# A change to a kernel

A Trainium2 kernel in Tile. Each change is traced through the code before it is run; then its result is given, and at the end why.

## The inputs

From the reference program:

~~~python
D_MODEL = 1024
BATCH = 1
SEQ = 512
DEPTH = 1
CHUNK = 64
N_META = 16
Q_BLOCK = 128
EPS = 1e-6
GLA_HEADS = 4
GLA_DK = 64
GLA_DV = 128
GLA_GATE_RANK = 16
GLA_TAU = 16.0
GLA_QK = GLA_HEADS * GLA_DK
GLA_VW = GLA_HEADS * GLA_DV
MLA_HEADS = 4
MLA_Q_RANK = 256
MLA_KV_RANK = 128
MLA_NOPE = 128
MLA_ROPE = 64
MLA_V = 128
MLA_OUT = MLA_HEADS * MLA_V
ROPE_BASE = 10000.0
D_MIX = GLA_VW + MLA_OUT
IN_WIDTHS = (GLA_QK, GLA_QK, GLA_VW, GLA_VW, GLA_GATE_RANK, MLA_Q_RANK, MLA_KV_RANK, MLA_ROPE)
D_IN = sum(IN_WIDTHS)
N_GROUPS = 8
EXPERTS_PER_GROUP = 8
N_EXPERTS = N_GROUPS * EXPERTS_PER_GROUP
TOP_K = 2
D_EXPERT = 512
MOE_BLOCK = 128
HG_HEADS = 8
HG_DK = 64
HG_DV = 64
HG_WIDTH = HG_HEADS * HG_DK
CONV_WIDTH = 512
CONV_K = 3
N_BRANCH = 2
PEER_HEADS = 8
PEER_NKEYS = 128
PEER_N = PEER_NKEYS * PEER_NKEYS
PEER_QDIM = 256
PEER_HALF = PEER_QDIM // 2
PEER_TOPK = 16
PEER_BLOCK = 128
IN_SPLITS = [HG_WIDTH] * 4 + [CONV_WIDTH] * 3 + [N_BRANCH * D_MODEL]
def setup_inputs(seed=0):
    out = dict(first_inputs(seed))
    for name, value in second_inputs(seed + 1).items():
        if name != "x":
            out[name + "_2"] = value
    return out
def setup_inputs(seed=0):
    import zlib
    import numpy as np
    out = dict(_drawn_inputs(seed))
    spreads = {}
    factors = {'mla_q_norm': 4.65,
     'mla_kv_norm': 3.791,
     'router_group_b': 11.61,
     'router_expert_b': 12.656,
     'hg_lb_logits_2': 4.142,
     'hg_out_norm_g_2': 12.171,
     'norm_final_g_2': 23.859,
     'gla_b_a': 3.236,
     'gla_out_norm': 6.238,
     'ffn_norm': 3.574,
     'norm_ffn_g_2': 10.805}
    for name, (base, spread) in spreads.items():
        noise = np.random.default_rng([zlib.crc32(name.encode()), seed]).standard_normal(out[name].shape)
        drawn = base * np.exp(spread * noise) if base else spread * noise
        out[name] = __import__('jax').numpy.asarray(drawn.astype(out[name].dtype))
    for name, factor in factors.items():
        out[name] = (out[name] * factor).astype(out[name].dtype)
    return out
~~~

## The kernel

This version passes the check below. Parts that the changes do not touch are left out, as marked.

~~~python
import math
from contextlib import ExitStack
from itertools import chain
import numpy as np
import concourse.bass as bass
import concourse.tile as tile
from concourse import mybir
from concourse._compat import with_exitstack
FT = mybir.dt.float32
FR = mybir.dt.float32r
BF = mybir.dt.bfloat16
F16 = mybir.dt.float16
I32 = mybir.dt.int32
U32 = mybir.dt.uint32
I8 = mybir.dt.int8
AF = mybir.ActivationFunctionType
OP = mybir.AluOpType
AX = mybir.AxisListType
PS = bass.MemoryType.PSUM
D = 1024
T = 512
NM = 16
L = T + NM
# ... lines 24 to 31 left out
VOFF = {}
# ... lines 33 to 40 left out
def split(k, pool, src, shape, tag, bufs, tags=None):
    nc = k.nc
    th, tl = tags or (tag + "h", tag + "l")
    hi = pool.tile(shape, FR, name=tag + "h", tag=th, bufs=bufs)
    lo = pool.tile(shape, FR, name=tag + "l", tag=tl, bufs=bufs)
    nc.scalar.activation(hi, src, AF.Copy)
    nc.vector.tensor_tensor(lo, src, hi.bitcast(FT), op=OP.subtract)
    return hi, lo
def mm3(k, outs, wh, wl, xh, xl, first=True, last=True):
    nc = k.nc
    kc = wh.shape[1]
    for c in range(kc):
        for n, (w, x) in enumerate(((wh, xh), (wh, xl), (wl, xh))):
            for o, s in outs:
                nc.tensor.matmul(o, w[:, c, :], x[:, c, s], start=first and c == 0 and n == 0,
                                 stop=last and c == kc - 1 and n == 2)
def phase_a(k):
    tc, nc, I = k.tc, k.nc, k.I
    hT = k.hT
    X0 = slice(NM, L)
    halves = (slice(0, HL), slice(HL, L))
    with ExitStack() as ctx:
        sb = ctx.enter_context(tc.tile_pool(name="a_sb", bufs=1, reuse_waits="tile"))
        wk = ctx.enter_context(tc.tile_pool(name="a_wk", bufs=2, reuse_waits="tile"))
        pools = ctx.enter_context(ExitStack())
        ps = pools.enter_context(tc.tile_pool(name="a_ps", bufs=2, reuse_waits="tile", space=PS))
        def pm(n=1, parts=128):
            if n == 1:
                t = ps.tile([128, 512], FT, name="mm", tag="mm", bufs=4)
            else:
                t = ps.tile([128, 2, 512], FT, name="uu", tag="uu", bufs=2)
            return t
        gain = lambda n, c: k.vecs[:, VOFF[n] + c:VOFF[n] + c + 1]
        xg = [sb.tile([128, 8, L], FR, name=f"xg{i}", tag="big", bufs=2) for i in range(2)]
        xh, xl = xg
        rstd = sb.tile([128, L], FT, name="rstd")
# ... lines 77 to 101 left out
        sq = wk.tile([128, L], FT, name="sums", tag="t528", bufs=5)
# ... lines 103 to 116 left out
        def evac(dst, p, s=None):
# ... lines 118 to 127 left out
        def unit512(w, c0, dst, uu=False):
# ... lines 129 to 154 left out
        nc.scalar.activation(e, e, AF.Exp, scale=-1.0)
# ... lines 156 to 175 left out
            el = wk.tile([128, L], FT, name="el", tag="t528", bufs=5)
# ... lines 177 to 300 left out
        wh, wl = split(k, wk, wkv[:, :, 512:], [128, 1, 512], "w8", 2)
# ... lines 302 to 328 left out
        t = wk.tile([128, L], FT, name="ts", tag="t528", bufs=5)
# ... lines 330 to 342 left out
        scale = 192.0 ** -0.5
        def mla_scores(h, j):
            a, c = h % 2, h // 2
            rows = slice(64 * a, 64 * a + 64)
# ... lines 347 to 350 left out
            for n, (i, a0, a1) in enumerate(parts):
                nc.tensor.matmul(p[:, i, :a1 - a0], qn[:, h, q], kn[:, h, a0:a1], start=True, stop=False,
                                 skip_group_check=True)
# ... lines 354 to 356 left out
            nc.tensor.matmul(p[:, i, a1 - a0 - 64:a1 - a0], mrow, nrow, start=False, stop=True,
                             skip_group_check=True)
            np_ = len(parts)
            w_ = parts[0][2]
            src = p[:, :np_, :w_]
# ... lines 362 to 386 left out
        def gla_out(u):
            o = slice(128 * u, 128 * u + 128)
            wh, wl = (wk.tile([128, 4, 128], FR, name=f"wo{n}", tag=f"w8{n}", bufs=2) for n in "hl")
# ... lines 390 to 397 left out
        steps = [(h, j) for h in range(4) for j in range(4)]
        ahead, Ps = 2, {}
        GA, GO = {1: 3}, [2, 4, 6, 8, 10, 12, 14, 16]
        for i in range(len(steps) + ahead):
# ... lines 402 to 408 left out
            if i >= ahead:
                h, j = steps[i - ahead]
                if j == 0:
                    po = ps.tile([128, 512], FT, name="mm", tag="mm", bufs=4)
# ... lines 413 to 418 left out
        ps8 = ctx.enter_context(tc.tile_pool(name="a_ps8", bufs=1, reuse_waits="tile", space=PS))
        po = [ps8.tile([128, 512], FT, name=f"po{u}") for u in range(8)]
        for c in range(4):
            if c % 2 == 0:
                w = k.load(I["w_out"][2 + c // 2], [128, 2, 1024])
            wh, wl = split(k, wk, w[:, c % 2], [128, 1024], "w8", 2)
# ... lines 425 to 435 left out
def col_sums(k, out, xs, t0s=(0, 128, 256, 384)):
    for j, t0 in enumerate(t0s):
# ... lines 438 to 442 left out
def col_rsqrt(k, pool, v, tag, out=None):
    nc = k.nc
    tt, ts = nc.vector.tensor_tensor, nc.vector.tensor_scalar
# ... lines 446 to 448 left out
    tt(t, y, y, op=OP.mult)
    tt(t, t, v, op=OP.mult)
# ... lines 451 to 453 left out
    k.behind = a.ins, b.ins
# ... lines 455 to 459 left out
def phase_b(k):
    tc, nc, I = k.tc, k.nc, k.I
    G, E = 16, 64
    gain = lambda n, c: k.vecs[:, VOFF[n] + c:VOFF[n] + c + 1]
    hx = k.hT[:, :, NM:]
    with ExitStack() as ctx:
        sb = ctx.enter_context(tc.tile_pool(name="b_sb", bufs=1, reuse_waits="tile"))
        wk = ctx.enter_context(tc.tile_pool(name="b_wk", bufs=2, reuse_waits="tile"))
        ps = ctx.enter_context(tc.tile_pool(name="b_ps", bufs=1, reuse_waits="tile", space=PS))
        k.ring2 = (ctx.enter_context(tc.tile_pool(name="b_ring", bufs=10, reuse_waits="tile")), 10)
        def pm(tag="m", bufs=2):
            return ps.tile([128, 512], FT, name="p" + tag, tag=tag, bufs=bufs)
# ... lines 472 to 485 left out
        tt, ts, stt = nc.vector.tensor_tensor, nc.vector.tensor_scalar, nc.vector.scalar_tensor_tensor
        act = nc.scalar.activation
        gb = k.vecs[:, VOFF["ffn_norm"]:VOFF["ffn_norm"] + 8, None].to_broadcast([128, 8, 72])
        tt(wr, wr, gb, op=OP.mult)
        sums = pm("g", 1)
# ... lines 491 to 503 left out
        rstd = col_rsqrt(k, sb, v, "rs")
        u3 = [sb.tile([128, 4, D], BF, name=f"u{n}") for n in range(3)]
        def rows(c4):
# ... lines 507 to 523 left out
        gl, el = lt[:, :, 0:8], lt[:, :, 8:72]
# ... lines 525 to 527 left out
        t8 = sb.tile([128, 4, 8], FT, name="t8")
        io8 = iof[:, None, 0:8].to_broadcast([128, 4, 8])
        io64 = iof[:, None, 0:64].to_broadcast([128, 4, 64])
        nc.vector.tensor_reduce(col(0), gl, axis=AX.X, op=OP.max)
        tt(t8, gl, bc(col(0), 8), op=OP.is_equal)
        stt(t8, t8, -64.0, io8, op0=OP.mult, op1=OP.add)
        nc.vector.tensor_reduce(col(1), t8, axis=AX.X, op=OP.min)
        ts(col(1), col(1), 64.0, None, op0=OP.add)
        t9 = sb.tile([128, 4, 8], FT, name="t9")
        tt(t9, io8, bc(col(1), 8), op=OP.not_equal)
# ... lines 538 to 547 left out
        o1 = sb.tile([128, 4, 64], FT, name="o1")
# ... lines 549 to 552 left out
        tt(mask, o1, o2, op=OP.add)
# ... lines 554 to 566 left out
        behind = []
        def gather(g, place=place, late=False):
            sg = wk.tile([128, 4, 4, 32], BF, name="sg", bufs=2)
            for j in range(4):
                behind.append(tt(sg[:, j], place[:, j, 4 * g:4 * g + 4, None].to_broadcast([128, 4, 32]), io32,
                                 op=OP.is_equal).ins)
            xs = wk.tile([128, 8, 128], FT, name="xs", bufs=2)
            def part(c4):
                p = pm("x", 2)
                for c in range(4):
                    o = slice(512 * c4 + 128 * c, 512 * c4 + 128 * c + 128)
                    for j in range(4):
                        for n, u in enumerate(u3):
                            nc.tensor.matmul(p[:, 128 * c:128 * c + 128], u[:, j, o], sg[:, j],
                                             start=j == 0 and n == 0, stop=j == 3 and n == 2)
                for c in range(4):
                    act(xs[:, 4 * c4 + c], p[:, 128 * c:128 * c + 128], AF.Copy, scale=gain("ffn_norm", 4 * c4 + c))
            def finish():
                part(1)
                pa = pm("m", 2)
                for j in range(4):
                    nc.tensor.matmul(pa[:, 0:17], sg[:, j], aux[:, j, g], start=j == 0, stop=j == 3)
                ga = wk.tile([128, 4], FT, name="ga", bufs=2)
                t = wk.tile([128, 17], FT, name="gt", bufs=2)
                nc.vector.tensor_copy(t, pa[:, 0:17])
                t3 = t[:, 0:12].rearrange("p (a b) -> p a b", a=3)
                stt(t3, t3, 1.0, k.blk4[:, None, :].to_broadcast([128, 3, 4]), op0=OP.mult, op1=OP.mult,
                    accum_out=ga[:, 0:1])
                tt(ga[:, 2:4], t[:, 12:15:2], t[:, 13:16:2], op=OP.add)
                tt(ga[:, 1:2], ga[:, 3:4], t[:, 16:17], op=OP.add)
                st = flat("st", FR)
                ts(st, io1, ga[:, 2:3], None, op0=OP.is_equal)
                return ga, st
            part(0)
            return xs, finish if late else finish()
        def experts(g, nxt, after=None, which=None, early=()):
            xs, fin = nxt
# ... lines 604 to 613 left out
            ga, st = fin
# ... lines 615 to 621 left out
            ht = flat("ht").rearrange("p (a b) -> p a b", a=4)
            act(ht, p.rearrange("p (a b) -> p a b", a=4), AF.Copy)
            pd = [pm("x", 2) for _ in range(2)]
            for half in range(2):
                ws = [k.load(I["expert_down"][4 * g + e, half], [128, 2, 1024], which) for e in range(4)]
                for f in range(2):
                    for n in range(2):
                        for e in range(4):
                            s = slice(32 * e, 32 * e + 32)
                            nc.tensor.matmul(pd[n][s], ht[:, 2 * half + f, s], ws[e][:, f, 512 * n:512 * n + 512],
                                             start=half == 0 and f == 0, stop=half == 1 and f == 1,
                                             skip_group_check=True)
# ... lines 634 to 646 left out
        with tc.issue_after(behind[-1]):
# ... lines 648 to 661 left out
            rp = sb.tile([128, 3, 4], BF, name="rp")
# ... lines 663 to 686 left out
        _, vals = nc.values_load_multi_w_load_instructions(
# ... lines 688 to 698 left out
def phase_c(k):
    tc, nc, I = k.tc, k.nc, k.I
    gain = lambda n, c: k.vecs[:, VOFF[n] + c:VOFF[n] + c + 1]
    tt, ts, stt = nc.vector.tensor_tensor, nc.vector.tensor_scalar, nc.vector.scalar_tensor_tensor
    act = nc.scalar.activation
    hx = k.hT[:, :, NM:]
    with ExitStack() as ctx:
        sb = ctx.enter_context(tc.tile_pool(name="c_sb", bufs=1, reuse_waits="tile"))
        wk = ctx.enter_context(tc.tile_pool(name="c_wk", bufs=2, reuse_waits="tile"))
        ps = ctx.enter_context(tc.tile_pool(name="c_ps", bufs=1, reuse_waits="tile", space=PS))
        k.ring2 = (ctx.enter_context(tc.tile_pool(name="c_ring", bufs=2, reuse_waits="tile")), 2)
        hg = ctx.enter_context(ExitStack())
        hp = hg.enter_context(tc.tile_pool(name="c_hg", bufs=2, reuse_waits="tile"))
        def pm(tag="m", bufs=4):
            return ps.tile([128, 512], FT, name="p" + tag, tag=tag, bufs=4)
        def tmp(name, shape=(128, T), dt=FT):
            return wk.tile(list(shape), dt, name=name, tag="t", bufs=7)
        xh, xl = [sb.tile([128, 8, T], FR, name=f"xg{i}", tag="big", bufs=2) for i in range(2)]
        gg = sb.tile([128, 2, 8], FT, name="gg")
# ... lines 718 to 720 left out
        sums = [pm("h") for _ in range(2)]
# ... lines 722 to 766 left out
        pieces = {}
        def unit(name, i):
# ... lines 769 to 774 left out
            wh, wl = split(k, wk, w[:, :, o:o + 128], [128, 8, 128], "w8", 2)
# ... lines 776 to 780 left out
        for c in range(8):
            if c % 4 == 0:
                w = k.load(I["w2_v"][c // 4], [128, 4, 512])
            if c % 2 == 0:
                wh, wl = split(k, wk, w[:, c % 4:c % 4 + 2], [128, 2, 512], "w8", 2)
# ... lines 786 to 829 left out
        acc = hp.tile([128, 8, 128], FT, name="acc", bufs=1)
# ... lines 831 to 834 left out
        def hg_core(i, z):
# ... lines 836 to 867 left out
            def scores(n, kx, m, t0, d=None):
                w = lambda t: t.rearrange("p (x y) -> p x y", y=2 * m)[:, :, t0:t0 + m]
                qx = qxs[n % 2]
# ... lines 871 to 900 left out
            po = pm("h", 4)
# ... lines 902 to 925 left out
        hg.close()
        mp = ctx.enter_context(tc.tile_pool(name="c_mp", bufs=1, reuse_waits="tile"))
        ah, al, bh, bl = (mp.tile([128, 4, T], FR, name=n) for n in ("ah", "al", "bh", "bl"))
        m = mp.tile([128, 8, T], FT, name="m")
        for y, h, l in ((ya, ah, al), (yb, bh, bl)):
            for i in range(4):
                act(h[:, i], y[:, i], AF.Copy)
                tt(l[:, i], y[:, i], h[:, i].bitcast(FT), op=OP.subtract)
        def branch(name, u, h, l):
            if u % 4 == 0:
                pieces[name] = k.load(I["w2_" + name][u // 4], [128, 4, 512])
            o = 128 * (u % 4)
            wh, wl = split(k, wk, pieces[name][:, :, o:o + 128], [128, 4, 128], "w8", 2)
            p = pm("h", 4)
            mm3(k, [(p, slice(0, T))], wh, wl, h, l)
            return p
        gates = []
        for u in range(8 + 1):
            if u < 8:
                gates.append([tmp("ga"), tmp("gb")])
                for t, n in zip(gates[u], ("ga", "gb")):
                    tt(t, unit(n, u), r12[:, 0], op=OP.mult)
                    act(t, t, AF.Sigmoid)
            if u >= 1:
                v = u - 1
                ga, gb = gates[v]
                tt(m[:, v], branch("wa", v, ah, al), ga, op=OP.mult)
                tt(gb, branch("wb", v, bh, bl), gb, op=OP.mult)
                tt(m[:, v], m[:, v], gb, op=OP.add)
        mh, ml = [sb.tile([128, 8, T], FR, name=f"m{i}", tag="big", bufs=2) for i in range(2)]
        for u in range(8):
            act(mh[:, u], m[:, u], AF.Copy)
            tt(ml[:, u], m[:, u], mh[:, u].bitcast(FT), op=OP.subtract)
        sums = pm("h")
        for u in range(8):
            if u % 2 == 0:
                w = k.load(I["w2_out"][u // 2], [128, 8, 256])
            o = 128 * (u % 2)
            wh, wl = split(k, wk, w[:, :, o:o + 128], [128, 8, 128], "w8", 2)
            p = pm()
            mm3(k, [(p, slice(0, T))], wh, wl, mh, ml)
            tt(hx[:, u], hx[:, u], p, op=OP.add)
            sq = tmp("sq")
            act(sq, hx[:, u], AF.Square)
            group_sums(k, sums, u, sq)
        sq = tmp("sums")
        nc.vector.tensor_copy(sq, sums)
        pt = pm("h")
        group_cols(k, sq, pt)
        ts(k.rcol[:, 0], pt[:, 0:4], 1.0 / D, EPS, op0=OP.mult, op1=OP.add)
        k.rstd = col_rsqrt(k, sb, k.rcol[:, 0], "rd", k.rcol[:, 1])
    k.ring2 = (None, 0)
def phase_d(k):
    tc, nc, I = k.tc, k.nc, k.I
    gain = lambda n, c: k.vecs[:, VOFF[n] + c:VOFF[n] + c + 1]
# ... lines 981 to 1043 stand in the diff
            r = ep.tile([128, 128], FT, name="rep", tag="rep", bufs=2)[:, :n]
# ... lines 1045 to 1071 stand in the diff
            for o, a0, a1, nb in ((0, 0, 4, 16), (64, 4, 16, 4)):
                sh = [128, 8, a1 - a0, nb]
                tt(cand[:, :, o:o + (a1 - a0) * nb].rearrange("p h (a b) -> p h a b", b=nb),
                   tv[0][:, j, :, a0:a1, None].to_broadcast(sh), tv[1][:, j, :, None, 0:nb].to_broadcast(sh), op=OP.add)
            for h in range(8):
                top16(top[:, h], cand[:, h], pos[:, h], 112)
                if h % 3 == 2:
                    yield
            sm = ep.tile([128, 8], FT, name="sm", bufs=2)
            smb = sm[:, :, None].to_broadcast([128, 8, 16])
            nc.vector.tensor_copy(sm, top[:, :, 0])
            tt(top, top, smb, op=OP.subtract)
            act(top, top, AF.Exp)
            nc.vector.tensor_reduce(sm, top, axis=AX.X, op=OP.add)
            nc.vector.reciprocal(sm, sm)
            tt(top, top, smb, op=OP.mult)
            px = ep.tile([128, 4, 128], U32, name="px", bufs=1)
            pf = pos.rearrange("p h k -> p (h k)")
            ts(px[:, 0], pf, 4, None, op0=OP.logical_shift_right)
            ts(px[:, 1], pf, 15, None, op0=OP.bitwise_and)
            ts(px[:, 2], pf, 2, None, op0=OP.logical_shift_right)
            ts(px[:, 3], pf, 3, None, op0=OP.bitwise_and)
            pxf = ep.tile([128, 4, 128], F16, name="pxf", bufs=1)
            nc.vector.tensor_copy(pxf, px)
            ts(pxf[:, 2], pxf[:, 2], -12.0, None, op0=OP.add)
            pm64 = ep.tile([128, 128], I8, name="pm64", bufs=1)
            ts(pm64, pxf[:, 0], 3.5, None, op0=OP.is_gt)
            for n in range(2):
                nc.vector.copy_predicated(pxf[:, n], pm64, pxf[:, 2 + n])
            res = ep.tile([128, 2, 128], FT, name="res", bufs=2)
            yield
            for side in range(2):
                act(tie.rearrange("p n (h k) -> p n h k", h=8),
                    ti[side][:, j].rearrange("p h n -> p n h")[:, :, :, None].to_broadcast([128, 16, 8, 16]), AF.Copy)
                tt(eq, pxf[:, side, None, :].to_broadcast([128, 16, 128]), ion, op=OP.is_equal)
                tt(eq, eq, tie, op=OP.mult)
                for n in (8, 4, 2):
                    tt(eq[:, 0:n], eq[:, 0:n], eq[:, n:2 * n], op=OP.add)
# ... lines 1110 to 1125 stand in the diff
                act(g, p[:, 256:384], AF.Copy, scale=2.0 ** 15)
                gh = ep.tile([128, 128], F16, name="gh", bufs=1)
                nc.vector.tensor_copy(gh, g)
# ... lines 1129 to 1275 stand in the diff
                act(y[:, h[i]], out[j][i], AF.Square, accum_out=ss[:, i:i + 1])
            tt(ss[:, 2:3], ss[:, 0:1], ss[:, 1:2], op=OP.add)
            act(ss[:, 2:3], ss[:, 2:3], AF.Sqrt, scale=1.0 / D, bias=k.eps)
            nc.vector.reciprocal(ss[:, 3:4], ss[:, 2:3])
            for i, q in enumerate((nc.sync, nc.scalar)):
                stt(y[:, h[i]], out[j][i], ss[:, 3:4], gain_row[:, h[i]], op0=OP.mult, op1=OP.mult)
                q.dma_start(k.out[128 * j:128 * j + 128, h[i]], y[:, h[i]])
@with_exitstack
def body(ctx, tc, I, out):
    nc = tc.nc
    k = K()
    k.tc, k.nc, k.I, k.out = tc, nc, I, out
    cp = ctx.enter_context(tc.tile_pool(name="consts", bufs=1))
    rg = ctx.enter_context(tc.tile_pool(name="ring", bufs=RING))
    k.ring2, k.nload = (None, 0), 0
    def load(src, shape, which=None):
        three = len(src.shape) == 3
        pool, n2 = k.ring2
        k.nload += 1
        pool = rg if which == 1 or which is None and k.nload % (RING + n2) >= n2 else pool
        t = pool.tile([128, 2048], FT, name="w", tag="w")
        n = math.prod(shape[1:])
        v = t[:, :n]
        v3 = v.rearrange("p (a b) -> p a b", a=shape[1]) if len(shape) == 3 else v
# ... lines 1300 to 1306 stand in the diff
        nc.sync.dma_start(k.hT[:, 2 * i:2 * i + 2], I["h0T"][:, 2 * i:2 * i + 2])
    cst = cp.tile([128, len(CONSTS), 128], FT, name="cst")
    nc.scalar.dma_start(cst, I["consts"])
    k.ident, k.ones, k.cmask, k.before, blk4, k.ones64 = (cst[:, i] for i in range(len(CONSTS)))
    k.blk4, k.pick = blk4[:, 0:4], blk4[:, 4:5]
    k.rcol = cp.tile([128, 2, 4], FT, name="rcol")
    k.eps = cp.tile([128, 1], FT, name="eps")
    nc.gpsimd.memset(k.eps, EPS)
    phase_a(k)
    phase_b(k)
    phase_c(k)
    phase_d(k)
def _fm(w):
    kk, n = w.shape
    return w.reshape(kk // 128, 128, n).transpose(1, 0, 2)
def _pieces(w, n=256):
    return np.ascontiguousarray(np.stack([_fm(w[:, i:i + n]).reshape(128, -1) for i in range(0, w.shape[1], n)]))
def _kpieces(w, kc=2):
    n = w.shape[1]
    return np.ascontiguousarray(w.reshape(-1, kc, 128, n).transpose(0, 2, 1, 3).reshape(-1, 128, kc * n))
def layout(inp):
    g = lambda n: np.asarray(inp[n])
    A = {}
    h0 = np.concatenate([g("meta_tokens"), g("x")[0]], axis=0)
    A["h0T"] = np.ascontiguousarray(_fm(h0.T))
    cols = []
    rb = np.concatenate([g("router_group_b")[0], g("router_expert_b")[0]])
# ... lines 1334 to 1337 left out
    for n, w in _VECS:
        v = vec[n] if n in vec else g(n).reshape(-1)
        cols.append(v.reshape(w, 128).T)
    A["vecs"] = np.ascontiguousarray(np.concatenate(cols, axis=1))
    idx = np.arange(128)
    con = {"ident": np.eye(128), "ones": np.ones((128, 128)),
           "before": idx[:, None] < idx[None, :],
           "blk4": np.where(idx[None, :] < 4, idx[:, None] // 32 == idx[None, :], idx[:, None] % 32 == 0),
           "ones64": idx[:, None] // 64 == idx[None, :] // 64,
           "chunk_causal": (idx[:, None] // 64 == idx[None, :] // 64) & (idx[:, None] <= idx[None, :])}
    A["consts"] = np.ascontiguousarray(np.stack([con[n].astype(np.float32) for n in CONSTS], axis=1))
    inv = np.float32(10000.0) ** (-np.arange(0, 64, 2, dtype=np.float32) / np.float32(64))
    ang = np.arange(L, dtype=np.float32)[:, None] * inv[None, :]
    c, s = np.cos(ang).T, np.sin(ang).T
    A["rope"] = np.ascontiguousarray(
        np.stack([np.concatenate([c, c, c, c]), np.concatenate([-s, s, -s, s])], axis=1).astype(np.float32))
    w = g("w_in")[0]
    q, kk, v, r, al, ql, kvl, kr = np.split(w, np.cumsum([256, 256, 512, 512, 16, 256, 128]), axis=1)
    flat = lambda a: np.ascontiguousarray(_fm(a).reshape(128, -1))
    A["w_in0"] = flat(np.concatenate([kvl, kr, al], axis=1))
# ... lines 1358 to 1363 left out
    sw = np.concatenate([ro[:, :, 32:], ro[:, :, :32]], axis=2)
    A["w_qb"] = flat(np.concatenate([nope.reshape(256, 512), ro.reshape(256, 256), sw.reshape(256, 256)], axis=1))
# ... lines 1366 to 1375 left out
    A["level_masks"] = np.ascontiguousarray(np.stack(
        [(s_ == t_)[:, 0::2], ((s_ == t_) | (s_ + 1 == t_))[:, 1::2]]
        + [((s_ // (2 * m) == t_ // (2 * m)) & (s_ % (2 * m) < m))[:, idx % (2 * m) >= m] for m in LEVELS[1:]],
        axis=1).astype(np.float32))
# ... lines 1380 to 1400 left out
    arrays, I = {}, {}
    for n, a in layout(inputs).items():
        arrays["in_" + n] = a
        I[n] = nc.dram_tensor("in_" + n, a.shape, mybir.dt.from_np(a.dtype), kind="ExternalInput").ap()
# ... lines 1405 to 1409 left out
~~~

## The check

Each version is built for the chip and then run in the instruction-level simulator with its race detector on. The run must end, and the outputs must be finite and agree with the reference within bounds. A version can fail by a data race, a semaphore race, a deadlock, NaN or inf, wrong values, a read of memory that it has not written, or a refusal by the build. The simulator fills memory that was never written with NaN and refuses most reads of bytes that still belong to an earlier tile. Tile gives a tile its slot at its first write; tiles of one tag take their slots in the order in which the code first writes them, while other ready work may be reordered; a deadlock over slots is found when the kernel is built.

## Change 1, to the kernel above

~~~diff
--- before.py
+++ after.py
@@ -981,63 +981,48 @@
     tt, ts, stt = nc.vector.tensor_tensor, nc.vector.tensor_scalar, nc.vector.scalar_tensor_tensor
     act = nc.scalar.activation
     hx = k.hT[:, :, NM:]
-    NJ, JG, TB, ND, NB = 128, 4, 32, 384, 3
-    NG = ND // TB
-    JS, G0, U0, RT, NG2 = 72, 20, 30, 2, 122
+    NJ, JG, TB, ND, NS = 128, 4, 32, 256, 2
+    NG, N0 = ND // TB, 128 * NS
+    JR, JA = 56, 28
+    JL = NJ - JR
+    RT, GU = 1, 3
     with ExitStack() as ctx:
         dr = ctx.enter_context(tc.tile_pool(name="d_dram", bufs=1, space=bass.MemoryType.DRAM))
         sb = ctx.enter_context(tc.tile_pool(name="d_sb", bufs=1, reuse_waits="tile"))
-        wk = ctx.enter_context(tc.tile_pool(name="d_wk", bufs=2, reuse_waits="tile"))
         pg = ctx.enter_context(tc.tile_pool(name="d_pg", bufs=2, reuse_waits="tile", space=PS))
         early = ctx.enter_context(ExitStack())
         ep = early.enter_context(tc.tile_pool(name="d_ep", bufs=1, reuse_waits="tile"))
         ps = early.enter_context(tc.tile_pool(name="d_ps", bufs=1, reuse_waits="tile", space=PS))
         def pm(tag="a", bufs=3):
             return (pg if tag == "g" else ps).tile([128, 512], FT, name="p" + tag, tag=tag, bufs=bufs)
-        def tmp(name, n=T):
-            return wk.tile([128, T], FT, name=name, tag="t", bufs=5)[:, :n]
-        ek = ep.tile([128, 3584], FT, name="ek", tag="gs", bufs=2)
-        keys = ek[:, 0:2048].rearrange("p (a b) -> p a b", a=16)
-        tv = [ek[:, 2048 + 512 * i:2560 + 512 * i].rearrange("p (j h k) -> p j h k", j=4, h=8) for i in range(2)]
-        ti = [ek[:, 3072 + 256 * i:3328 + 256 * i].bitcast(F16).rearrange("p (j h k) -> p j h k", j=4, h=8)
-              for i in range(2)]
-        el = ep.tile([128, 4096], FT, name="el", tag="gs", bufs=2)
-        f16s = lambda o: el[:, o:o + 1024].bitcast(F16).rearrange("p (n k) -> p n k", n=16)
-        tie, eq, ion = f16s(0), f16s(1024), f16s(2048)
-        cand = el[:, 3072:3968].rearrange("p (h c) -> p h c", h=8)
-        nc.scalar.dma_start(keys, I["peer_keys"])
+        tv = [ep.tile([128, 4, 8, 16], FT, name=f"tv{i}") for i in range(2)]
+        ti = [ep.tile([128, 4, 8, 16], F16, name=f"ti{i}") for i in range(2)]
+        tie, eq, ion = (ep.tile([128, 16, 128], F16, name=n) for n in ("tie", "eq", "ion"))
+        cand = ep.tile([128, 8, 112], FT, name="cand")
         nc.gpsimd.iota(ion, pattern=[[1, 16], [0, 128]], base=0, channel_multiplier=0,
                        allow_small_or_imprecise_dtypes=True)
         io = ep.tile([128, 128], F16, name="io")
         nc.gpsimd.iota(io, pattern=[[1, 128]], base=0, channel_multiplier=0, allow_small_or_imprecise_dtypes=True)
         rstd = pm("g", 2)
         col_rows(k, rstd, k.rstd)
-        xh, xl = [sb.tile([128, 8, T], FR, name=f"xg{i}") for i in range(2)]
-        ht = sb.tile([128, D], FT, name="ht")
-        xs = []
-        for c4 in range(2):
-            p = pm("o")
-            for c in range(4 * c4, 4 * c4 + 4):
-                u = tmp("u")
-                with tc.issue_after(xs[c - 2] if c > 1 else k.behind[1]):
-                    stt(u, hx[:, c], gain("norm_ffn_g_2", c), rstd, op0=OP.mult, op1=OP.mult)
-                act(xh[:, c], u, AF.Copy)
-                xs.append(tt(xl[:, c], u, xh[:, c].bitcast(FT), op=OP.subtract).ins)
-                nc.tensor.transpose(p[:, 128 * (c % 4):128 * (c % 4) + 128], u[:, ND:], k.ident)
-            act(ht[:, 512 * c4:512 * c4 + 512], p, AF.Copy)
-        gdr = dr.tile([NG, 128, NJ, TB], FT, name="gdr")
-        stage = {}
-        pieces = {}
-        def u_chunk(j, dst):
-            if j % 2 == 0:
-                pieces["u"] = k.load(I["peer_u"][j // 2], [128, 2, 1024])
-            w = pieces["u"][:, j % 2].rearrange("p (a b) -> p a b", a=8)
-            with tc.high_priority(100):
-                wh, wl = split(k, wk, w, [128, 8, 128], "w8", 3)
-            pace[0] = wh[:, 0, 0:1].bitcast(FT)
-            p = pm() if j < JS else pm("g", 2)
-            mm3(k, [(p[:, :ND], slice(0, ND))], wh, wl, xh, xl)
-            act(dst, p[:, :ND], AF.Gelu)
+        x = sb.tile([128, 8, T], FT, name="x")
+        ht = [sb.tile([128, D], FT, name=f"ht{j}") for j in range(NS)]
+        for c in range(8):
+            stt(x[:, c], hx[:, c], gain("norm_ffn_g_2", c), rstd, op0=OP.mult, op1=OP.mult)
+        hdr = dr.tile([128, 8, T], FT, name="hdr")
+        nc.scalar.dma_start(hdr, hx)
+        k.free_h()
+        qx = ExitStack()
+        qp = qx.enter_context(tc.tile_pool(name="d_qp", bufs=1, reuse_waits="tile", side="right"))
+        keys = qp.tile([128, 16, 128], FT, name="keys")
+        nc.scalar.dma_start(keys, I["peer_keys"])
+        scores = qp.tile([128, 16, 2, 128], FT, name="scores")
+        def rows_of(j):
+            for c4 in range(2):
+                p = pm("o", 3)
+                for c in range(4):
+                    nc.tensor.transpose(p[:, 128 * c:128 * c + 128], x[:, 4 * c4 + c, 128 * j:128 * j + 128], k.ident)
+                act(ht[j][:, 512 * c4:512 * c4 + 512], p, AF.Copy)
         def top16(vals, src, idx, n):
             nc.vector.max(vals[:, 0:8], src)
             nc.vector.max_index(idx[:, 0:8], vals[:, 0:8], src)
@@ -1045,27 +1030,29 @@
             nc.vector.match_replace(r, vals[:, 0:8], src, -3.0e38)
             nc.vector.max(vals[:, 8:16], r)
             nc.vector.max_index(idx[:, 8:16], vals[:, 8:16], r)
-        ia = sb.tile([128, 128], I32, name="ia")
-        gg = sb.tile([128, 128], FT, name="gg")
-        hk = ep.tile([128, 4, ND], FT, name="hk")
+        def best(side, h, j, src):
+            ix = ep.tile([128, 2, 16], U32, name="ix", bufs=2)
+            for i in range(2):
+                top16(tv[side][:, j + i, h], src[:, 128 * i:128 * i + 128], ix[:, i], 128)
+            nc.vector.tensor_copy(ti[side][:, j:j + 2, h], ix)
         def first(h):
             w = k.load(I["peer_wq"][h], [128, 8, 256])
             for side in range(2):
-                with tc.issue_after(k.behind[0]), \
-                        tc.issue_after(k.behind[1] if h + side == 0 else xs[7 - 3 * (h == 0)]):
-                    wh, wl = split(k, wk, w[:, :, 128 * side:128 * side + 128], [128, 8, 128], "w8", 3)
                 p = pm()
-                mm3(k, [(p, slice(0, T))], wh, wl, xh, xl)
-                q = tmp("q")
+                for c in range(8):
+                    nc.tensor.matmul(p, w[:, c, 128 * side:128 * side + 128], x[:, c], start=c == 0, stop=c == 7)
+                q = ep.tile([128, T], FT, name="q", bufs=3)
                 act(q, p, AF.Copy)
-                p = pm("o")
+                p = pm("o", 3)
                 for j in range(4):
                     o = slice(128 * j, 128 * j + 128)
                     nc.tensor.matmul(p[:, o], q[:, o], keys[:, 2 * h + side], start=True, stop=True)
-                ix = ep.tile([128, 4, 16], U32, name="ix", bufs=2)
-                for j in range(4):
-                    top16(tv[side][:, j, h], p[:, 128 * j:128 * j + 128], ix[:, j], 128)
-                nc.vector.tensor_copy(ti[side][:, :, h], ix)
+                best(side, h, 0, p)
+                act(scores[:, 2 * h + side], p[:, 256:].rearrange("p (a b) -> p a b", a=2), AF.Copy)
+        ia = [sb.tile([128, 128], I32, name=f"ia{j}") for j in range(NS)]
+        iat = [sb.tile([128, 128], I32, name=f"iat{j}") for j in range(NS)]
+        gg = [sb.tile([128, 128], FT, name=f"gg{j}") for j in range(NS)]
+        hk = ep.tile([128, 4, ND], FT, name="hk")
         def second(j):
             top = ep.tile([128, 8, 16], FT, name="top", bufs=2)
             pos = ep.tile([128, 8, 16], U32, name="pos", bufs=2)
@@ -1110,16 +1097,18 @@
                 tt(res[:, side], eq[:, 0], eq[:, 1], op=OP.add)
                 yield
             gt = top.rearrange("p h k -> p (h k)")
-            if j == NB:
-                nc.vector.tensor_copy(gg, gt)
+            p = pm("o", 3)
+            if j < NS:
+                nc.vector.tensor_copy(gg[j], gt)
                 n = ep.tile([128, 128], FT, name="nn", bufs=1)
                 stt(n, res[:, 0], 128.0, res[:, 1], op0=OP.mult, op1=OP.add)
-                nc.vector.tensor_copy(ia, n)
+                nc.vector.tensor_copy(ia[j], n)
+                nc.tensor.transpose(p[:, 0:128], n, k.ident)
+                act(iat[j], p[:, 0:128], AF.Copy)
             else:
-                p = pm("o")
-                for n, x in enumerate((res[:, 0], res[:, 1], gt)):
-                    nc.tensor.transpose(p[:, 128 * n:128 * n + 128], x, k.ident)
-                o = slice(128 * j, 128 * j + 128)
+                for n, y in enumerate((res[:, 0], res[:, 1], gt)):
+                    nc.tensor.transpose(p[:, 128 * n:128 * n + 128], y, k.ident)
+                o = slice(128 * (j - NS), 128 * (j - NS) + 128)
                 for n in range(2):
                     act(hk[:, n, o], p[:, 128 * n:128 * n + 128], AF.Copy)
                 g = ep.tile([128, 128], FT, name="g15", bufs=1)
@@ -1129,147 +1118,171 @@
                 nc.vector.tensor_copy(hk[:, 2, o], gh)
                 tt(hk[:, 3, o], g, gh, op=OP.subtract)
             yield
-        def gates():
+        gdr = dr.tile([NG, 128, JL, TB], FT, name="gdr")
+        def gates(ge):
             for tb in range(NG):
-                gs = ep.tile([128, NJ, TB], FT, name="gs", tag="gs", bufs=2)
-                for t8 in range(TB // 8):
-                    for t4 in range(2):
-                        p = pm("g", 2)
-                        o1, oh, ol = (ep.tile([128, 4, 128], F16, name=f"o{n}", bufs=3) for n in range(3))
-                        for i in range(4):
-                            t = tb * TB + 8 * t8 + 4 * t4 + i
-                            c = lambda n: hk[:, n, t:t + 1]
-                            ts(o1[:, i], io, c(0), None, op0=OP.is_equal)
-                            ts(oh[:, i], io, c(1), c(2), op0=OP.is_equal, op1=OP.mult)
-                            ts(ol[:, i], io, c(1), c(3), op0=OP.is_equal, op1=OP.mult)
-                            for n, o in enumerate((oh, ol)):
-                                nc.tensor.matmul(p[:, 128 * i:128 * i + 128], o1[:, i], o[:, i],
-                                                 start=n == 0, stop=n == 1)
-                        act(gs[:, :, 8 * t8 + 4 * t4:8 * t8 + 4 * t4 + 4].rearrange("p j t -> p t j"),
-                            p.rearrange("p (t j) -> p t j", t=4), AF.Copy, scale=2.0 ** -15)
-                    yield
+                gs = ep.tile([128, JL, TB], FT, name="gs", bufs=1)
+                for t4 in range(TB // 4):
+                    t0 = tb * TB + 4 * t4
+                    p = pm("g", 2)
+                    o1, oh, ol = (ep.tile([128, 4, 128], F16, name=f"o{n}", bufs=2) for n in range(3))
+                    for i in range(4):
+                        c = lambda n: hk[:, n, t0 + i:t0 + i + 1]
+                        ts(o1[:, i], io, c(0), None, op0=OP.is_equal)
+                        ts(oh[:, i], io, c(1), c(2), op0=OP.is_equal, op1=OP.mult)
+                        ts(ol[:, i], io, c(1), c(3), op0=OP.is_equal, op1=OP.mult)
+                        for n, o in enumerate((oh, ol)):
+                            nc.tensor.matmul(p[:, 128 * i:128 * i + 128], o1[:, i], o[:, i], start=n == 0, stop=n == 1)
+                    p3 = p.rearrange("p (t j) -> p t j", t=4)
+                    act(gs[:, :, 4 * t4:4 * t4 + 4].rearrange("p j t -> p t j"), p3[:, :, JR:], AF.Copy,
+                        scale=2.0 ** -15)
+                    for i, j0 in ((0, 0), (1, JA)):
+                        g = ge[i][:, :, t0:t0 + 4].rearrange("p j t -> p t j")
+                        stt(g, p3[:, :, j0:j0 + g.shape[2]], 2.0 ** -15, g, op0=OP.mult, op1=OP.mult)
+                    if t4 % 2:
+                        yield
                 nc.scalar.dma_start(gdr[tb], gs)
-        pace = [None]
-        out = {}
-        def residual(po, j, alone=False):
+        pieces = {}
+        def u_chunk(j, dst):
+            if j % 2 == 0:
+                pieces["u"] = k.load(I["peer_u"][j // 2], [128, 2, 1024])
+            w = pieces["u"][:, j % 2].rearrange("p (a b) -> p a b", a=8)
+            p = pm("g", 2) if j >= JR else pm()
             for c in range(8):
-                nc.tensor.matmul(po[c // 4][:, 128 * (c % 4):128 * (c % 4) + 128], hx[:, c, 128 * j:128 * j + 128],
-                                 k.ident, start=alone, stop=alone, skip_group_check=True)
-        def paced_rows():
-            r = sb.tile([128, D], FT, name="rows", bufs=4)
-            nc.gpsimd.tensor_copy(r[:, 0:1], pace[0])
+                nc.tensor.matmul(p[:, :ND], w[:, c], x[:, c, N0:], start=c == 0, stop=c == 7)
+            act(dst, p[:, :ND], AF.Gelu)
+        out, rp = {}, [None]
+        def residual(po, j):
+            for c in range(8):
+                nc.tensor.matmul(po[c // 4][:, 128 * (c % 4):128 * (c % 4) + 128], hres[0][:, c, 128 * j:128 * j + 128],
+                                 k.ident, start=False, stop=False, skip_group_check=True)
+        hres = [None]
+        def gather(rows, idx):
+            pool, bufs = rp[0]
+            r = pool.tile([128, D], FT, name="rows", bufs=bufs)
+            nc.gpsimd.indirect_dma_start(out=r, out_offset=None, in_=rows,
+                                         in_offset=bass.IndirectOffsetOnAxis(ap=idx, axis=0))
             return r
-        dots = sb.tile([128, 128], FT, name="dots")
-        def gather(rows, n):
-            r = paced_rows()
-            nc.gpsimd.indirect_dma_start(out=r, out_offset=None, in_=rows,
-                                         in_offset=bass.IndirectOffsetOnAxis(ap=ia[:, n:n + 1], axis=0))
-            return r
-        def gathered_u():
+        def gathered_u(j):
+            dots = sb.tile([128, 128], FT, name=f"dots{j}")
             for n in range(128):
-                r = gather(I["peer_u_rows"], n)
-                stt(r, r, 1.0, ht, op0=OP.mult, op1=OP.mult, accum_out=dots[:, n:n + 1])
+                r = gather(I["peer_u_rows"], ia[j][:, n:n + 1])
+                stt(r, r, 1.0, ht[j], op0=OP.mult, op1=OP.mult, accum_out=dots[:, n:n + 1])
                 yield
             act(dots, dots, AF.Gelu)
-            tt(dots, dots, gg, op=OP.mult)
-        def gathered_v():
-            acc = sb.tile([128, D], FT, name="acc")
-            po = [pm("g", 2) for _ in range(2)]
-            residual(po, NB, True)
-            for n in range(128):
-                r = gather(I["peer_v"], n)
-                if n == 0:
-                    for i in range(2):
-                        o = slice(512 * i, 512 * i + 512)
-                        stt(acc[:, o], r[:, o], dots[:, 0:1], po[i], op0=OP.mult, op1=OP.add)
-                else:
-                    stt(acc, r, dots[:, n:n + 1], acc, op0=OP.mult, op1=OP.add)
-                yield
-            out[NB] = acc[:, 0:512], acc[:, 512:1024]
+            tt(gg[j], dots, gg[j], op=OP.mult)
+        def gathered_v(j, z, po):
+            p = pm("g", 2)
+            nc.tensor.transpose(p[:, 0:128], gg[j], k.ident)
+            act(z.rearrange("p (g y) -> p g y", g=4)[:, :, 0::33], p[:, 0:128].rearrange("p (g r) -> p g r", g=4), AF.Copy)
+            held = []
+            def add(r, rows):
+                for i in range(2):
+                    for g in range(4):
+                        o = 1024 * g + 32 * r
+                        nc.tensor.matmul(po[i][32 * g:32 * g + 32], z[:, o:o + 32], rows[g][:, 512 * i:512 * i + 512],
+                                         start=r == 0, stop=r == 31, skip_group_check=True)
+            for r in range(32):
+                rows = []
+                for g in range(4):
+                    rows.append(gather(I["peer_v"], iat[j][:, 32 * g + r:32 * g + r + 1]))
+                    yield
+                add(r, rows)
+                if r == 0:
+                    residual(po, j)
         def pull(g, n):
             for _ in range(n):
                 if next(g, 0) == 0:
                     return False
             return True
         def routing():
-            for j in (NB, 0, 1, 2):
+            for h in range(8):
+                for side in range(2):
+                    best(side, h, 2, scores[:, 2 * h + side].rearrange("p a b -> p (a b)"))
+                yield
+            for j in (2, 3):
                 yield from second(j)
-            yield from gates()
         for h in range(8):
             first(h)
-        rt, ga = routing(), chain(gathered_u(), gathered_v())
-        for n in range(JS):
-            if n % JG == 0:
-                st = stage[n // JG] = dr.tile([128, JG, ND], FT, name=f"st{n // JG}")
-            ge = tmp("ge", ND)
-            u_chunk(n, ge)
-            nc.scalar.dma_start(st[:, n % JG], ge)
-            if n >= G0:
-                pull(ga, (n - G0 + 1) * U0 // (JS - G0) - (n - G0) * U0 // (JS - G0))
+            if h < NS:
+                rows_of(h)
+        for j in range(NS):
+            for _ in second(j):
+                pass
+        rp[0] = sb, 5
+        qx.close()
+        gp = ctx.enter_context(tc.tile_pool(name="d_ge", bufs=1, reuse_waits="tile", side="right"))
+        ge = [gp.tile([128, n, ND], FT, name=f"ge{i}") for i, n in enumerate((JA, JR - JA))]
+        rt, ga = routing(), chain(*(gathered_u(j) for j in range(NS)))
+        taken = [0]
+        def some(n):
+            taken[0] += n
+            pull(ga, n)
+        for n in range(JR):
+            u_chunk(n, ge[n // JA][:, n % JA])
             pull(rt, RT)
+            some(GU)
         while pull(rt, 1):
-            pass
+            some(1)
+        for _ in gates(ge):
+            some(2)
         early.close()
         lp = ctx.enter_context(tc.tile_pool(name="d_lp", bufs=2, reuse_waits="tile"))
         po = ctx.enter_context(tc.tile_pool(name="d_po", bufs=1, reuse_waits="tile", space=PS))
-        for j in range(NB):
+        for j in range(NS, 4):
             out[j] = [po.tile([128, 512], FT, name=f"o{j}{i}") for i in range(2)]
-        ng, nf = NJ // JG, (NJ - JS) // JG
-        order = sorted(range(ng), key=lambda g: (g - JS // JG + 0.1) / nf if g >= JS // JG else (g + 0.9) / (ng - nf))
-        pairs = [(g, JG * g + j) for g in order for j in range(0, JG, 2)]
-        g4s, gls, ges = {}, {}, {}
+        hres[0] = lp.tile([128, 8, T], FT, name="hres", bufs=1)
+        nc.scalar.dma_start(hres[0], hdr)
+        z = lp.tile([128, 4096], FT, name="z", bufs=1)
+        nc.gpsimd.memset(z, 0.0)
+        def sums():
+            for j in range(NS):
+                p = [po.tile([128, 512], FT, name=f"os{i}", tag=f"os{i}") for i in range(2)]
+                yield from gathered_v(j, z, p)
+                if j < NS - 1:
+                    y = lp.tile([128, D], FT, name="y0", bufs=1)
+                    for i in range(2):
+                        act(y[:, 512 * i:512 * i + 512], p[i], AF.Copy)
+                    out[j] = y[:, 0:512], y[:, 512:1024]
+                else:
+                    out[j] = p
+        ng, nl = NJ // JG, JL // JG
+        order = sorted(range(ng), key=lambda g: (g - JR // JG + 0.1) / nl if g >= JR // JG else (g + 0.9) / (ng - nl))
+        ns = [JG * g + j for g in order for j in range(JG)]
+        g4, gl = [None], {}
         def ahead(i):
-            if i < len(pairs):
-                g, n2 = pairs[i]
-                if n2 % JG == 0:
-                    g4s[g] = lp.tile([128, NG, JG, TB], FT, name="g4", bufs=2)
-                    nc.scalar.dma_start(g4s[g], gdr[:, :, JG * g:JG * g + JG].rearrange("b p j t -> p b j t"))
-                    if g in stage:
-                        gls[g] = lp.tile([128, JG, ND], FT, name="gl", bufs=2)
-                        nc.scalar.dma_start(gls[g], stage[g])
-                if g not in stage:
-                    for n in (n2, n2 + 1):
-                        ges[n] = lp.tile([128, ND], FT, name="ge", bufs=4)
-                        u_chunk(n, ges[n])
-        def add(steps):
-            for t, n, wh, wl, vh, vl in steps:
-                o = slice(128 * t, 128 * t + 128)
-                for a, b in ((wh, vh), (wh, vl), (wl, vh)):
-                    for i in range(2):
-                        nc.tensor.matmul(out[t][i], a[:, o], b[:, 512 * i:512 * i + 512],
-                                         start=n == 0 and a is wh and b is vh, stop=n == NJ - 1 and a is wl,
-                                         skip_group_check=True)
-                if n == 0:
-                    residual(out[t], t)
-        ahead(0)
-        left = 256 - U0
-        for i, (g, n2) in enumerate(pairs):
-            ahead(i + 1)
-            vp = k.load(I["peer_v"].rearrange("(a j) d -> a j d", j=NJ)[:, n2:n2 + 2], [128, 2, 1024])
-            ops = []
-            for j in range(2):
-                n = n2 + j
-                vh, vl = split(k, lp, vp[:, j], [128, D], "v", 2)
-                W = tmp("W", ND)
-                b = lambda t: t.rearrange("p (a b) -> p a b", b=TB)
-                ge = gls[g][:, n % JG] if g in stage else ges.pop(n)
-                tt(b(W), g4s[g][:, :, n % JG], b(ge), op=OP.mult)
-                wh, wl = split(k, lp, W, [128, ND], "w", 6)
-                pace[0] = vh[:, 0:1].bitcast(FT)
-                x = (2 * i + j, wh, wl, vh, vl)
-                if i + 1 < len(pairs):
-                    add([(t, *x) for t in range(NB)])
-                else:
-                    ops.append(x)
-                m = 2 * i + j
-                pull(ga, min(left, (m + 1) * left // NG2) - min(left, m * left // NG2))
-            add([(t, *x) for t in range(NB) for x in ops])
-        while pull(ga, 1):
+            if i < NJ and ns[i] >= JR:
+                n = ns[i]
+                if n % JG == 0:
+                    g4[0] = lp.tile([128, NG, JG, TB], FT, name="g4", bufs=2)
+                    nc.scalar.dma_start(g4[0], gdr[:, :, n - JR:n - JR + JG].rearrange("b p j t -> p b j t"))
+                w = gl[n] = lp.tile([128, ND], FT, name="gl", bufs=4)
+                u_chunk(n, w)
+                b = w.rearrange("p (a b) -> p a b", b=TB)
+                tt(b, b, g4[0][:, :, n % JG], op=OP.mult)
+        rows_left = chain(ga, sums())
+        left = 128 * NS * 2 - min(128 * NS, taken[0])
+        AH = 2
+        for i in range(AH):
+            ahead(i)
+        for i, n in enumerate(ns):
+            ahead(i + AH)
+            if i % 2 == 0:
+                vp = k.load(I["peer_v"].rearrange("(a j) d -> a j d", j=NJ)[:, n:n + 2], [128, 2, 1024])
+            w = gl.pop(n) if n >= JR else ge[n // JA][:, n % JA]
+            for t in range(ND // 128):
+                for c in range(2):
+                    nc.tensor.matmul(out[NS + t][c], w[:, 128 * t:128 * t + 128], vp[:, i % 2, 512 * c:512 * c + 512],
+                                     start=i == 0, stop=i == NJ - 1, skip_group_check=True)
+                if i == 0:
+                    residual(out[NS + t], NS + t)
+            pull(rows_left, (i + 1) * left // NJ - i * left // NJ)
+        while pull(rows_left, 1):
             pass
-        gain_row = sb.tile([128, D], FT, name="ht")
+        gain_row = sb.tile([128, D], FT, name="ht0")
         nc.scalar.dma_start(gain_row, I["final_gain"])
-        for j in [NB] + list(range(NB)):
-            y = sb.tile([128, D], FT, name="rows", bufs=4)
+        for j in range(4):
+            y = sb.tile([128, D], FT, name="rows", bufs=5)
             ss = lp.tile([128, 4], FT, name="ss", bufs=4)
             h = [slice(512 * i, 512 * i + 512) for i in range(2)]
             for i in range(2):
@@ -1300,7 +1313,9 @@
         nc.sync.dma_start(v3 if three else v, src)
         return v3
     k.load = load
-    k.hT = cp.tile([128, 8, L], FT, name="hT")
+    hp = ctx.enter_context(ExitStack())
+    k.free_h = hp.close
+    k.hT = hp.enter_context(tc.tile_pool(name="h", bufs=1, side="right", reuse_waits="tile")).tile([128, 8, L], FT, name="hT")
     k.vecs = cp.tile([128, NV], FT, name="vecs")
     nc.scalar.dma_start(k.vecs, I["vecs"])
     for i in range(4):
~~~

### Trace

1. Hunks in order.
   - Constants: ND=256, NS=2, NG=8, N0=256, JR=56, JA=28, JL=72, RT=1, GU=3; `wk` goes.
   - Tiles: `tv`, `ti`, `tie`, `eq`, `ion`, `cand` become `ep` tiles. `x` replaces `xh`/`xl`; `ht` becomes two tiles. `hdr` holds a DRAM copy of `hx`, and `k.free_h()` follows.
   - A right-side pool `qp` holds `keys` and `scores`; `rows_of` is new.
   - `best` ranks two token blocks at a time; `first` ranks blocks 0 and 1 and saves blocks 2 and 3 in `scores`.
   - `second`: blocks 0 and 1 fill `ia`, `iat`, `gg`; blocks 2 and 3 fill `hk`.
   - `gates` multiplies in place into `ge` for j<56 and sends the rest to `gdr`. `u_chunk` uses plain fp32.
   - `gathered_v` uses matmuls with a diagonal `z`; `routing`, the driver loop, the pools `gp`, `lp`, `po`, the final loop and the `hT` pool change.

2. PSUM banks. Early: "g" 2, "a" 3, "o" 3, which is 8. After `early.close()`: "g" 2, o20/o21/o30/o31 4, os0/os1 2, again 8. Exactly full both times, and legal.

3. SBUF, per partition.
   - `sb`: 16384 + 8192 + 4×1024 + 5×4096 = 49152.
   - `ep`: about 57.8 KB. `gp`: 56×1024 = 57344.
   - Early sum: about 164 KB. The old early sum was 57.5 KiB `sb`, 34 KiB `wk`, 57 KiB `ep` and 16.5 KiB `hT`, about 165 KiB; its late stage was larger. The new late stage is 48 + 48 + 56 KiB. Growth is negative, so the total is not pursued.

4. `z`. `z.rearrange(... g=4)[:, :, 0::33]` names offsets 0, 33, ..., 1023: 32 per group. Column 1024g+32r+r receives the weights of token 32g+r. `z[:, o:o+32]` with o = 1024g+32r has only column r nonzero, and `rows[g]` came from `iat[j][:, 32g+r]`, the slots of that same token. First trip r=0, middle r=16, last r=31 all match. `nc.gpsimd.memset(z, 0.0)` writes the rest; block 1 rewrites the same diagonal.

5. Accumulation in `gathered_v`. Does `start=r == 0` in one quadrant clear another? The Trainium skill's PSUM page gives the zero region as bank × quadrants written, and each output is exactly one quadrant. `residual(po, j)` comes after all eight r=0 matmuls with start=False, so every bit it meets is set. For the dense blocks, `residual` follows i==0 in the same banks. Sound.

6. Gates. `p3[:, :, j0:j0+g.shape[2]]` has 28 columns, from 0 or 28; the staged part starts at JR=56. `gdr[:, :, n - JR:n - JR + JG]` for n=56 takes 0..3, for n=124 takes 68..71. `ge` is fully written by trips 0..55 before `gates(ge)` starts. One SBUF and one PSUM input for `stt`: legal on VectorE.

7. Main loop slots. `gl` has 4 buffers with at most three live (i, i+1, i+2). `g4` has 2 and changes only at n%4==0, groups staying contiguous. `rows` has 5 while `add` holds 4; PE consumption needs only those four gathers. Taken: 56×3 + 32×2 = 232; left = 512−232 = 280, and the tail loop drains any remainder.

8. `iat`. `n` holds integers up to 16383, exact in fp32; ScalarE copies PSUM fp32 to int32 in SBUF. The gather then reads `iat[j][:, 32g+r]` on partitions as slots. Closed by `act(iat[j], p[:, 0:128], AF.Copy)`.

9. `hT`. After `k.free_h()`, who reads `hx`? `residual` now uses `hres[0]`, loaded from `hdr`, itself written by `nc.scalar.dma_start(hdr, hx)` before the close. `x` is computed before it too. No later printed read of `hx`.

10. `qp`. `scores = qp.tile([128, 16, 2, 128], ...)`; `first(h)` writes `scores[:, 2 * h + side]` for all 16 planes. Who reads it, and when? Only `routing`: `best(side, h, 2, scores[:, 2 * h + side]...)`. The order of the driver is:
   - `for h in range(8): first(h)`;
   - `second(0)`, `second(1)`;
   - `qx.close()`;
   - `gp = ... side="right"` with `ge0` of 28×1024 = 28672 bytes;
   - `rt = routing()`, a generator that runs nothing until pulled;
   - n=0: `u_chunk(0, ge[0][:, 0])`, then `pull(rt, RT)`, where the first read of `scores` occurs.

   So all 16 reads of `scores` are issued after its pool has closed. `keys` does not share the problem, since its last reader is `first(7)`.

11. Do the bytes overlap? `qp` is 8192 + 16384 = 24576 bytes on the right. After `k.free_h()` and `qx.close()` that side is empty, and `gp` takes 57344 bytes from the same edge, covering all of `qp`. `ge0` alone spans 28672. First trip: the Gelu writes `ge0` column block 0 before heads 0 of `best(…, 2, …)` are traced. By trip 7, where head 7 reads planes 14 and 15, eight chunks (8192 bytes) of `ge0` have been written, and the whole tile has been allotted at its first write.

12. Could something hold `ge0` back until those reads? The only printed line that ends the life of `scores` is `qx.close()`, before them, and no dependency names `ge` against `scores`. A release computed from all later accessors would make `ge0` wait on VectorE reads that need nothing from `ge`; that would be slow but ordered. The printed lines do not establish this, since the close stands before the reads. By contrast `early.close()` stands after `while pull(rt, 1)`, the order which this pool lacks.

13. Forecast. Space, banks, indices, accumulation and slots are expected to hold. The one fault found is the read of `scores` after `qx.close()`, in bytes given to `ge0`: a read of memory belonging to another tile, met in the first trips of the 56-chunk loop on the direct reading. A race report or wrong routing for blocks 2 and 3 would be other faces of the same fault; a pass is left some room if the release follows the last accessor.

Verdict before the run: it reads memory that it has not written, or goes out of bounds (chance of passing: 20 in 100).

### Result

The version passed the check. It also gave the right result on a Trainium2 chip.

## Why change 1 passed

A near version read memory that it had not written, or went out of bounds:

~~~text
RuntimeError: Attempt to read data for sbuf tensor ge0_16254 (id: 1765) accessed memory that's potentially conflicting with
  - bh_14307 (line 928, id: 1512)
  - bl_14308 (line 928, id: 1513)
  - m_14309 (line 929, id: 1514)
~~~

From that version to this one:

~~~diff
--- before.py
+++ after.py
@@ -986,5 +986,5 @@
     JR, JA = 56, 28
     JL = NJ - JR
-    RT, GU = 3, 3
+    RT, GU = 1, 3
     with ExitStack() as ctx:
         dr = ctx.enter_context(tc.tile_pool(name="d_dram", bufs=1, space=bass.MemoryType.DRAM))
@@ -1196,5 +1196,5 @@
                     return False
             return True
-        def routing(ge):
+        def routing():
             for h in range(8):
                 for side in range(2):
@@ -1203,5 +1203,4 @@
             for j in (2, 3):
                 yield from second(j)
-            yield from gates(ge)
         for h in range(8):
             first(h)
@@ -1215,5 +1214,5 @@
         gp = ctx.enter_context(tc.tile_pool(name="d_ge", bufs=1, reuse_waits="tile", side="right"))
         ge = [gp.tile([128, n, ND], FT, name=f"ge{i}") for i, n in enumerate((JA, JR - JA))]
-        rt, ga = routing(ge), chain(*(gathered_u(j) for j in range(NS)))
+        rt, ga = routing(), chain(*(gathered_u(j) for j in range(NS)))
         taken = [0]
         def some(n):
@@ -1226,4 +1225,6 @@
         while pull(rt, 1):
             some(1)
+        for _ in gates(ge):
+            some(2)
         early.close()
         lp = ctx.enter_context(tc.tile_pool(name="d_lp", bufs=2, reuse_waits="tile"))
~~~

The easiest place to break was the in-place multiply in `gates`: `stt(g, p3[:, :, j0:j0+g.shape[2]], 2.0 ** -15, g, ...)` reads all 28 columns of `ge[0]`, then of `ge[1]`. Only `u_chunk(n, ge[n // JA][:, n % JA])`, over n = 0 to 55, writes them before that multiply. This version starts `for _ in gates(ge):` after that loop and after `while pull(rt, 1):`, so every column has a writer traced earlier. That is a rule of the code.

In the near version `routing` ended in `yield from gates(ge)` with RT = 3. Routing yields 8 times for heads and 6 times in each of two `second` calls, 20 in all. The 21st pull, in trip n = 6, therefore entered `gates` when columns 0 to 6 of `ge0` were written and 7 to 27 were not. Those bytes still belonged to `bh`, `bl` and `m`, which the message names.

The other risk, reading `scores` after `qx.close()`, also holds. A tile's release depends on all its accessors, so reads traced after the close still hold back reuse of the bytes. This mechanism is inferred; the clean run agrees with it.

The trace in hindsight. Steps 10 to 13 went wrong in what they concluded, though the order of calls listed in step 10 is right. They took `qx.close()` as the end of life of `scores`; step 12 named the possibility that release follows all accessors and then set it aside. The code shows the order can be met: `best(side, h, 2, scores[...])` is VectorE work that reads nothing from `ge`, so a writer of `ge` can wait for it without a cycle.

Step 11 also put `ge0` over `qp` unchecked. The near run's message names `bh`, `bl` and `m` for `ge0`, and neither `keys` nor `scores`. So likely `ge1` lies over the 24576 bytes of `qp`, and its first write comes at trip 28, well after the last read of `scores` at trip 7.

Step 6 had the deciding fact in one sentence: "`ge` is fully written by trips 0..55 before `gates(ge)` starts". It was right and closed the real risk. The counts in step 7, 232 taken and 280 left, stand.

To carry over. When generators are interleaved with the loop that fills a tile, count the yields to find the trip at which a whole-tile read begins, and compare it with the columns written by then. Reads traced after a pool's close should be judged by what the tile's release waits on, not by the place of the close.
